# A change to a kernel

A Trainium2 kernel in Tile for eight cores. Each change is traced through the code before it is run; then its result is given, and at the end why.

## The inputs

From the reference program:

~~~python
D_MODEL = 2048
BATCH = 1
SEQ = 256
DEPTH = 1
MLSTM_WIDTH = D_MODEL // 2
MLSTM_HEADS = 4
MLSTM_V_DIM = MLSTM_WIDTH // MLSTM_HEADS
MLSTM_QK_DIM = MLSTM_V_DIM // 2
MLSTM_CHUNK = 64
CONV_WIDTH = 4
S5_WIDTH = D_MODEL - MLSTM_WIDTH
S5_GROUP = 16
S5_GROUPS = S5_WIDTH // S5_GROUP
S5_STATE = 64
DT_MIN = 1e-3
DT_MAX = 1e-1
D_MIX = MLSTM_WIDTH + S5_WIDTH
QK_COLS = 2 * MLSTM_HEADS * MLSTM_QK_DIM
V_COLS = MLSTM_HEADS * MLSTM_V_DIM
O_COLS = MLSTM_WIDTH
GATE_COLS = MLSTM_HEADS
IN_COLS = QK_COLS + V_COLS + O_COLS + 2 * GATE_COLS + S5_WIDTH
D_FF = ((8 * D_MODEL // 3 + 255) // 256) * 256
EPS = 1e-6
kernel_name = "macaron_mlstm_s5_hybrid"
~~~

The reference program's inputs, by name, type and shape, before any split over the cores:

~~~text
x: bfloat16 [1, 256, 2048]
ffn1_norm: bfloat16 [1, 2048]
ffn1_w1: bfloat16 [1, 2048, 5632]
ffn1_w3: bfloat16 [1, 2048, 5632]
ffn1_w2: bfloat16 [1, 5632, 2048]
mix_norm: bfloat16 [1, 2048]
w_in: bfloat16 [1, 2048, 4104]
conv_w: bfloat16 [1, 4, 1024]
conv_b: bfloat16 [1, 1024]
b_i: bfloat16 [1, 4]
b_f: bfloat16 [1, 4]
mlstm_norm: bfloat16 [1, 1024]
lam_re: bfloat16 [1, 64, 64]
lam_im: bfloat16 [1, 64, 64]
log_dt: bfloat16 [1, 64]
b_re: bfloat16 [1, 64, 64, 16]
b_im: bfloat16 [1, 64, 64, 16]
c_re: bfloat16 [1, 64, 16, 64]
c_im: bfloat16 [1, 64, 16, 64]
d_skip: bfloat16 [1, 64, 16]
w_glu: bfloat16 [1, 1024, 1024]
b_glu: bfloat16 [1, 1024]
w_out: bfloat16 [1, 2048, 2048]
ffn2_norm: bfloat16 [1, 2048]
ffn2_w1: bfloat16 [1, 2048, 5632]
ffn2_w3: bfloat16 [1, 2048, 5632]
ffn2_w2: bfloat16 [1, 5632, 2048]
final_norm: bfloat16 [2048]
~~~

## The kernel

This version passes the check below. Parts that the changes do not touch are left out, as marked.

~~~python
from concourse import mybir
import concourse.bass as bass
from concourse.masks import make_identity, make_upper_triangular
BF = mybir.dt.bfloat16
F32 = mybir.dt.float32
FP16 = mybir.dt.float16
G8 = [list(range(8))]
A8 = ("core_a", "core_b", "hbm")
H4 = ("core_a", "core_b")
ALU = mybir.AluOpType
AF = mybir.ActivationFunctionType
EPS = 1e-6
MAGIC = 12582912.0
DBG = False
def input_shard_spec():
    return {
        "ffn1_w1": (None, None, A8), "ffn1_w3": (None, None, A8), "ffn1_w2": (None, A8, None),
        "ffn2_w1": (None, None, A8), "ffn2_w3": (None, None, A8), "ffn2_w2": (None, A8, None),
        "b_i": (None, H4), "b_f": (None, H4), "mlstm_norm": (None, A8),
        "lam_re": (None, A8, None), "lam_im": (None, A8, None), "log_dt": (None, A8),
        "b_re": (None, A8, None, None), "b_im": (None, A8, None, None),
        "c_re": (None, A8, None, None), "c_im": (None, A8, None, None),
        "d_skip": (None, A8, None), "w_glu": (None, None, A8), "b_glu": (None, A8),
    }
def kernel(tc, ins, outs):
    nc = tc.nc
    out = outs[0]
    V, S, T, GP, SY = nc.vector, nc.scalar, nc.tensor, nc.gpsimd, nc.sync
    def dbg(name, ap, dt):
        if DBG:
            d = nc.dram_tensor("dbg_" + name, list(ap.shape), dt, kind="Internal")
            SY.dma_start(out=d.ap(), in_=ap)
    with tc.sbuf_pool(name="sb", bufs=1) as sb, tc.psum_pool(name="ps", bufs=1) as pp, \
            tc.manual_schedule(engines={mybir.EngineType.PE, mybir.EngineType.Activation, mybir.EngineType.DVE, mybir.EngineType.SP}):
        cnt = [0]
        def bank(i, shape, dt=F32):
            cnt[0] += 1
            return pp.tile(shape, dt, name=f"bk{i}_{cnt[0]}", tag=f"b{i}")
        def tl(name, shape, dt=F32, **kw):
            return sb.tile(shape, dt, name=name, **kw)
        def warm(n, b):
            pw_ = bank(b, [128, 512])
            for _ in range(n):
                T.matmul(pw_[:, 0:128], lhsT=onesb[:], rhs=onesb[:], start=True, stop=True)
        dep = mybir.DependencyInfo(mybir.DependencyClass.Sync, mybir.DependencyReason.DATA)
        chain = []
        def bulk(out_, in_, window=3, after=None):
            d = SY.dma_start(out=out_, in_=in_)
            if after is not None:
                tc.add_manual_dep(d.ins, after.ins.name, dep, reason="bulk load gate")
            if window and len(chain) >= window:
                tc.add_manual_dep(d.ins, chain[-window].ins.name, dep, reason="bulk load window")
            chain.append(d)
# ... lines 54 to 73 left out
        pid = SY.partition_id()
        hd = SY.snap(pid // 2)
        vpid = V.partition_id()
        vhd = V.snap(vpid // 2)
        vhalf = V.snap(vpid % 2)
        xown = tl("xown", [128, 2048], BF, tag="wq")[0:32, :]
        def dyn_small():
            SY.dma_start(out=xown, in_=ins["x"][0][bass.ds(pid * 32, 32), :])
            cw, cb = ins["conv_w"][0], ins["conv_b"][:, :]
            for i in range(2):
                SY.dma_start(out=prow[4 * i:4 + 4 * i, :], in_=cw[:, bass.ds(hd * 128 + 512 * i, 128)])
                SY.dma_start(out=prow[8 + i:9 + i, :], in_=cb[:, bass.ds(hd * 128 + 512 * i, 128)])
        w13t = [tl(f"w13_{c}", [128, 4, 1408], BF) for c in range(4)]
        def load_ffn(n, win, after=None, chunks=(0, 1, 2, 3), parts=(0, 1, 2)):
            w1 = ins[n + "_w1"][0].rearrange("(o p) c -> p o c", p=128)
            w3 = ins[n + "_w3"][0].rearrange("(o p) c -> p o c", p=128)
            for c in chunks:
                w = w13t[c]
                step = 2 if n == "ffn1" and c == 0 else 4
                for q in range(0, 4, step):
                    o, qs = slice(4 * c + q, 4 * c + q + step), slice(q, q + step)
                    for p_ in parts:
                        a_ = after if c == chunks[0] and p_ == parts[0] else None
                        if p_ == 0:
                            bulk(w[:, qs, 0:704], w1[:, o, :], win, a_)
                        elif p_ == 1:
                            bulk(w[:, qs, 768:1408], w3[:, o, 0:640], win, a_)
                        else:
                            bulk(w[:, qs, 704:768], w3[:, o, 640:704], win, a_)
        w2t = []
        for c in range(4):
            w2t.append(tl(f"w2_{c}", [128, 6, 512], BF))
            GP.memset(w2t[c][64:128, 5, :].bitcast(F32), 0.0)
        def load_w2(n):
            w2d = ins[n + "_w2"][0]
            for c in range(4):
                w = w2t[c]
                cs = slice(512 * c, 512 * c + 512)
                bulk(w[:, 0:5, :], w2d[0:640, cs].rearrange("(o p) c -> p o c", p=128))
                bulk(w[0:64, 5, :], w2d[640:704, cs])
            return w2t
        load_ffn("ffn1", 3, None, (0, 1))
# ... lines 116 to 175 left out
        GP.memset(Xp[:, :, :, 0:1], 0.0)
        ssq = tl("ssq", [128, 2])
        sqs = tl("sqs", [128, 2048], BF, tag="wk")
        sqs2 = tl("sqs2", [128, 2048], BF, tag="wu")
        lms = tl("lms", [128, 2])
        rst = tl("rst", [128, 2])
        dg = tl("dg", [128, 2, 128], FP16)
        pw = bank(5, [128, 512])
        for i in range(54):
            if i == 16:
                pcol = bank(7, [128, 16], BF)
                T.transpose(pcol[:], nrow1[:], idb[0:16, 0:16])
            T.matmul(pw[:, 0:128], lhsT=onesb[:], rhs=onesb[:], start=True, stop=True)
        colv = tl("colv", [128, 76])
        ssh = tl("ssh", [128, 5])
        def sq_act(t, a, b, i):
            S.activation(out=sqs[:, a:b], in_=xrow[:, t, a:b], func=AF.Square, accum_out=ssh[:, i:i + 1])
        def sq_dve(t, a, b, i):
            V.scalar_tensor_tensor(out=sqs2[:, a:b], in0=xrow[:, t, a:b], scalar=1.0, in1=xrow[:, t, a:b], op0=ALU.mult, op1=ALU.mult, accum_out=ssh[:, i:i + 1])
        sq_act(0, 0, 1024, 0)
        sq_dve(0, 1024, 2048, 1)
        V.tensor_scalar(out=colv[:, 0:16], in0=pcol[:], scalar1=1.0 / 16, scalar2=None, op0=ALU.mult)
        V.tensor_add(out=ssq[:, 0:1], in0=ssh[:, 0:1], in1=ssh[:, 1:2])
        sq_act(1, 0, 1024, 2)
        sq_dve(1, 1024, 1536, 3)
        sq_act(1, 1536, 2048, 4)
        V.tensor_reduce(out=ssq[:, 1:2], in_=ssh[:, 2:5], axis=mybir.AxisListType.X, op=ALU.add)
        for t in (0, 1):
            S.activation(out=lms[:, t:t + 1], in_=ssq[:, t:t + 1], func=AF.Ln, scale=1.0 / 2048, bias=epsc[:])
            S.activation(out=rst[:, t:t + 1], in_=lms[:, t:t + 1], func=AF.Exp, scale=-0.5)
            V.tensor_scalar(out=dg[:, t, :], in0=idf[:], scalar1=rst[:, t:t + 1], scalar2=16.0, op0=ALU.mult, op1=ALU.mult)
        res0 = tl("res0", [128, 16, 32], tag="x0")
        cbh = tl("cbh", [128, 3])
        def late_columns():
            pcol2 = bank(7, [128, 320], BF)
            T.transpose(pcol2[:, 0:48], nrow[:], idb[0:48, 0:48])
            T.transpose(pcol2[:, 48:60], prow[:], idb[0:12, 0:12])
            for i in range(2):
                T.transpose(pcol2[:, 64 + 128 * i:192 + 128 * i], cn[:, i].rearrange("p a b -> p (a b)"), idb[:])
            state["pc"] = pcol2[:, 64:320]
            V.tensor_copy(out=colv[:, 16:76], in_=pcol2[:, 0:60])
            V.tensor_scalar(out=cbh[:], in0=colv[:, 72:75], scalar1=0.5, scalar2=None, op0=ALU.mult)
            pr = bank(6, [128, 16, 32], BF)
            for o in range(16):
                T.transpose(pr[:, o, :], xown[:, o * 128:(o + 1) * 128], idb[0:32, 0:32])
            V.tensor_copy(out=res0[:], in_=pr[:])
        xT = tl("xT", [128, 4096], FP16, tag="xT")[:].rearrange("p (o t) -> p o t", o=16)
        state = {}
        pxs = [[bank(2 * b + t, [128, 4, 128]) for t in range(2)] for b in range(4)]
        for t in range(2):
            for b in range(4):
                for k in range(4):
                    T.matmul(pxs[b][t][:, k, :], lhsT=xrow[:, t, (4 * b + k) * 128:(4 * b + k + 1) * 128], rhs=dg[:, t, :], start=True, stop=True)
        def x_evac(b, t, eng):
            ts = slice(128 * t, 128 * t + 128)
            if eng is V:
                state["xev"] = V.tensor_tensor(out=xT[:, 4 * b:4 * b + 4, ts], in0=pxs[b][t][:],
                                in1=colv[:, 4 * b:4 * b + 4].unsqueeze(2).broadcast_to([128, 4, 128]), op=ALU.mult)
            else:
                for k in range(4):
                    o = 4 * b + k
                    S.activation(out=xT[:, o, ts], in_=pxs[b][t][:, k, :], func=AF.Copy, scale=colv[:, o:o + 1])
        for b, t, eng in ((0, 0, V), (1, 0, S), (0, 1, V), (1, 1, V), (2, 0, S), (2, 1, V), (3, 0, S), (3, 1, V)):
            x_evac(b, t, eng)
        V.tensor_copy(out=idh[:], in_=idb[:])
        wi = ins["w_in"][0].rearrange("(o p) c -> p o c", p=128)
        wu = tl("wu", [128, 2048], BF, tag="wu")[:].rearrange("p (o c) -> p o c", o=16)
        wq = tl("wq", [128, 2048], BF, tag="wq")[:].rearrange("p (o c) -> p o c", o=16)
        wk = tl("wk", [128, 2048], BF, tag="wk")[:].rearrange("p (o c) -> p o c", o=16)
        wvo = tl("wvo", [128, 6272], BF, tag="wvo")[:].rearrange("p (o c) -> p o c", o=16)
        def load_in(c, what, after=None):
            o = slice(4 * c, 4 * c + 4)
            if "v" in what:
                bulk(wvo[:, o, 0:256], wi[:, o, bass.ds(hd * 256 + 1024, 256)], 4, after)
                bulk(wvo[:, o, 256:384], wi[:, o, bass.ds(pid * 128 + 2048, 128)], 4)
            if "u" in what:
                with nc.allow_non_contiguous_dma(reason="gate columns"):
                    bulk(wvo[:, o, 384:392], wi[:, o, 3072:3080], 4)
                bulk(wu[:, o, :], wi[:, o, bass.ds(pid * 128 + 3080, 128)], 4)
            if "q" in what:
                bulk(wq[:, o, :], wi[:, o, bass.ds(hd * 128, 128)], 4)
                bulk(wk[:, o, :], wi[:, o, bass.ds(hd * 128 + 512, 128)], 4)
        for c, what in ((0, "uqv"), (1, "uqv"), (2, "u"), (3, "u"), (2, "q"), (3, "q")):
            load_in(c, what)
        wglu = tl("wglu", [128, 8, 128], BF)
        gbf = tl("gbf", [128, 2])
        gnh = tl("gnh", [128, 128])
        def precompute_vec():
            V.tensor_copy(out=cvec[:], in_=cvi[:])
            lf_ = tl("lf_", [128, 3, 4])
            V.tensor_copy(out=lf_[:], in_=lam[:])
            lr, li = lf_[:, 0, :], lf_[:, 1, :]
            V.tensor_copy(out=cn[:, :, 1, :], in_=cn[:, :, 0, :])
            dt = tl("dt", [128, 4])
            S.activation(out=dt[:], in_=lf_[:, 2, :], func=AF.Exp)
            ar = tl("ar", [128, 4])
            V.tensor_mul(out=ar[:], in0=lr, in1=dt[:])
            f0 = tl("f0", [128, 4])
            V.tensor_mul(out=f0[:], in0=li, in1=dt[:])
            V.tensor_scalar(out=f0[:], in0=f0[:], scalar1=0.15915494309189535, scalar2=None, op0=ALU.mult)
            rn = tl("rn", [128, 4])
            V.tensor_scalar(out=rn[:], in0=f0[:], scalar1=MAGIC, scalar2=MAGIC, op0=ALU.add, op1=ALU.subtract)
            V.tensor_sub(out=f0[:], in0=f0[:], in1=rn[:])
            mga = tl("mga", [128, 4, 5])
            V.tensor_tensor(out=mga[:], in0=ar[:].unsqueeze(2).broadcast_to([128, 4, 5]),
                            in1=cvec[:, 64:69].unsqueeze(1).broadcast_to([128, 4, 5]), op=ALU.mult)
            mg = tl("mg", [128, 4, 5])
            S.activation(out=mg[:], in_=mga[:], func=AF.Exp)
            th = tl("th", [128, 4])
            S.preload_act_table_set("silu_and_others")
            S.activation(out=th[:], in_=ar[:], func=AF.Tanh, scale=0.5)
            ph = tl("ph", [128, 576], tag="t1")[:, 0:552].rearrange("p (a b c) -> p a b c", a=2, b=4, c=69)
            V.tensor_tensor(out=ph[:, 1], in0=f0[:].unsqueeze(2).broadcast_to([128, 4, 69]),
                            in1=cvec[:].unsqueeze(1).broadcast_to([128, 4, 69]), op=ALU.mult)
            V.tensor_scalar(out=ph[:, 0], in0=ph[:, 1], scalar1=0.25, scalar2=None, op0=ALU.add)
            pr_ = tl("pr_", [128, 576], tag="t0")[:, 0:552].rearrange("p (a b c) -> p a b c", a=2, b=4, c=69)
            V.tensor_scalar(out=pr_[:], in0=ph[:], scalar1=MAGIC, scalar2=MAGIC, op0=ALU.add, op1=ALU.subtract)
            V.tensor_sub(out=ph[:], in0=ph[:], in1=pr_[:])
            sc = tl("sc", [128, 2, 4, 69])
            S.activation(out=sc[:], in_=ph[:], func=AF.Sin, scale=6.2831845)
            sh = tl("sh", [128, 4])
            S.activation(out=sh[:], in_=f0[:], func=AF.Sin, scale=3.1415925)
            state["sc"] = sc
            L = tl("L", [128, 2, 4, 5])
            for i in range(2):
                V.tensor_mul(out=L[:, i], in0=sc[:, i, :, 64:69], in1=mg[:])
            decay = tl("decay", [128, 2, 4, 64])
            V.memset(decay[:], 0.0)
            for i in range(2):
                V.tensor_scalar(out=decay[:, i, :, 1:64], in0=mg[:, :, 4:5].broadcast_to([128, 4, 63]),
                                scalar1=1.0, scalar2=None, op0=ALU.mult)
            state["decay"] = decay
            nsn = tl("nsn", [128, 4, 64])
            V.tensor_scalar(out=nsn[:], in0=sc[:, 1, :, 0:64], scalar1=-1.0, scalar2=None, op0=ALU.mult)
            state["nsn"] = nsn
            rot = tl("rot", [128, 3, 4, 64], BF)
            V.tensor_copy(out=rot[:, 0:2], in_=sc[:, :, :, 0:64])
            V.tensor_copy(out=rot[:, 2], in_=nsn[:])
            state["rot"] = rot
            a_ = tl("a_", [128, 4])
            t1 = tl("t1", [128, 4])
            V.tensor_scalar(out=t1[:], in0=th[:], scalar1=-1.0, scalar2=1.0, op0=ALU.mult, op1=ALU.add)
            V.reciprocal(out=t1[:], in_=t1[:])
            V.scalar_tensor_tensor(out=a_[:], in0=th[:], scalar=2.0, in1=t1[:], op0=ALU.mult, op1=ALU.mult)
            V.tensor_mul(out=a_[:], in0=a_[:], in1=sc[:, 0, :, 65])
            t2 = tl("t2", [128, 4])
            V.scalar_tensor_tensor(out=t2[:], in0=sh[:], scalar=-2.0, in1=sh[:], op0=ALU.mult, op1=ALU.mult)
            V.tensor_add(out=a_[:], in0=a_[:], in1=t2[:])
            b_ = L[:, 1, :, 1]
            dn = tl("dn", [128, 4])
            V.tensor_mul(out=dn[:], in0=lr, in1=lr)
            V.tensor_mul(out=t1[:], in0=li, in1=li)
            V.tensor_add(out=dn[:], in0=dn[:], in1=t1[:])
            V.reciprocal(out=dn[:], in_=dn[:])
            w = tl("w", [128, 2, 4])
            V.tensor_mul(out=w[:, 0], in0=a_[:], in1=lr)
            V.tensor_mul(out=t1[:], in0=b_, in1=li)
            V.tensor_add(out=w[:, 0], in0=w[:, 0], in1=t1[:])
            V.tensor_mul(out=w[:, 1], in0=b_, in1=lr)
            V.tensor_mul(out=t1[:], in0=a_[:], in1=li)
            V.tensor_sub(out=w[:, 1], in0=w[:, 1], in1=t1[:])
            for i in range(2):
                V.tensor_mul(out=w[:, i], in0=w[:, i], in1=dn[:])
            W = tl("W", [128, 2, 4, 4])
# ... lines 340 to 350 left out
            bb = [bf[:, i].unsqueeze(1).broadcast_to([128, 4, 4, 16]) for i in range(2)]
            q1 = tl("q1", [128, 576], tag="t2")[:, 0:256].rearrange("p (a b c) -> p a b c", a=4, b=4, c=16)
            q2 = tl("q2", [128, 576], tag="t3")[:, 0:256].rearrange("p (a b c) -> p a b c", a=4, b=4, c=16)
            for ri, (x0, y0, x1, y1, op) in enumerate(((0, 0, 1, 1, ALU.subtract), (0, 1, 1, 0, ALU.add))):
# ... lines 355 to 385 left out
        def precompute_k():
            c0 = state["c0"]
            pk = bank(4, [128, 4, 128])
            for d in range(4):
                for j in range(4):
                    for ri in range(2):
                        T.matmul(pk[:, d, 32 * j:32 * j + 32], lhsT=Bd[:, d, ri, 128 * j:128 * j + 128],
                                 rhs=c0[:, ri, 32 * j:32 * j + 32], start=ri == 0, stop=ri == 1)
            Tm = tl("Tm", [128, 4, 128], BF)
            V.scalar_tensor_tensor(out=Tm[:, 0, :], in0=idf[:], scalar=colv[:, 75:76], in1=pk[:, 0, :], op0=ALU.mult, op1=ALU.add)
            S.activation(out=Tm[:, 1:4, :], in_=pk[:, 1:4, :], func=AF.Copy)
            state["Tm"] = Tm
        def bt_transposes():
            state["pb"] = [bank(5 + h, [128, 4, 128], BF) for h in range(2)]
            for h in range(2):
                for e in range(2):
                    for ri in range(2):
                        for j in range(4):
                            T.transpose(state["pb"][h][32 * j:32 * j + 32, 2 * e + ri, :], Bd[:, 2 * h + e, ri, 160 * j:160 * j + 32], idb[:],
                                        tile_position=(0, 32 * j))
        def bt_evac(h, cp):
            for j in range(4):
                p_ = slice(32 * j, 32 * j + 32)
                cp(out=Bt[p_, 2 * h:2 * h + 2, :, j, :], in_=state["pb"][h][p_].rearrange("p (e r) s -> p e r s", r=2))
        precompute_vec()
        def ffn_w13_chunk(psf, w, c, xr):
            if c < 3:
                for kk in (0, 2):
                    for f in range(6):
                        for q in range(2):
                            mm13(psf, w, c, kk + q, f, xr)
            else:
                for f in (5, 0, 1, 2, 3, 4):
                    for kk in range(4):
                        mm13(psf, w, c, kk, f, xr)
        def mm13(psf, w, c, kk, f, xr):
            k = 4 * c + kk
            x_ = xr(k)
            if f < 5:
                T.matmul(psf[f][:, 0, :], lhsT=w[:, kk, 128 * f:128 * f + 128], rhs=x_, start=k == 0, stop=k == 15, skip_group_check=True)
                T.matmul(psf[f][:, 1, :], lhsT=w[:, kk, 768 + 128 * f:896 + 128 * f], rhs=x_, start=False, stop=k == 15, skip_group_check=True)
            else:
                T.matmul(psf[5][:, 0, :], lhsT=w[:, kk, 640:768], rhs=x_, start=k == 0, stop=k == 15, skip_group_check=True)
# ... lines 429 to 432 left out
            def finish():
                if pend:
                    pt, f, s, h3 = pend.pop()
                    V.tensor_mul(out=g[pt, f, :], in0=s[pt, :], in1=h3)
# ... lines 437 to 456 left out
        YB = ((6, 7), (0, 1), (2, 3), (4, 5))
        yst = {}
        def y_evac(out_, in_, scale, eng):
            if eng is V:
                V.tensor_scalar(out=out_, in0=in_, scalar1=scale, scalar2=None, op0=ALU.mult)
            else:
                S.activation(out=out_, in_=in_, func=AF.Copy, scale=scale)
# ... lines 464 to 492 left out
        class Exchange:
            def __init__(self, n, cc, sem0, res, gcol, do_ag):
                self.n, self.cc, self.sem0, self.res, self.gcol, self.do_ag = n, cc, sem0, res, gcol, do_ag
                self.dt = FP16 if n == "a" else BF
                self.units = [(0, 4), (4, 4), (8, 4)] + ([(12, 2), (14, 2)] if n == "c" else [(12, 4)])
                self.nu = len(self.units)
                self.rr = [self.region(rall_, u).bitcast(self.dt).rearrange("p (r f) -> p r f", r=8) for u in range(self.nu)]
                self.xn = None
                self.inc = {}
                self.sq = {}
                if do_ag:
                    self.ag = [self.region(agall, u).bitcast(self.dt).rearrange("p (s k t) -> p s k t", s=8, t=32) for u in range(self.nu)]
                    self.rall = tl(f"rall{n}", [128, 8, 32])
            def region(self, buf, u):
                k0, nk = self.units[u]
                return buf[:, 256 * k0:256 * (k0 + nk)]
            def shared(self):
                return [self.rall[:]]
            def send(self, c, ys):
                self.inc[c] = self.cc.remote_dma_broadcast_einops(
                    self.rr[c], ys.rearrange("p s k t -> p s (k t)"), remote_sem=self.cc.sems[self.sem0 + c],
                    rearrange="R p S f -> S p R f")
            def reduce(self, c, on_dve=False):
                n = self.n
                k0, nk = self.units[c]
                ks = slice(k0, k0 + nk)
                if c == 0:
                    self.xn = tl(f"xn{n}", [128, 16, 32], tag="x0" if n == "b" else "x1")
                self.cc.wait_inc(self.cc.sems[self.sem0 + c], self.inc[c], acquire=[self.rr[c]])
                if on_dve:
                    psm = tl(f"red{n}{c}", [128, 4, 32], tag="red")[:, 0:nk, :]
                    V.tensor_reduce(out=psm.rearrange("p k t -> p (k t)"), in_=self.rr[c].rearrange("p r f -> p f r"), axis=mybir.AxisListType.X, op=ALU.add)
                else:
                    psm = bank(6, [128, nk, 32])[:]
                    for r in range(8):
                        T.matmul(psm.rearrange("p k t -> p (k t)"), lhsT=idh[:] if self.dt is FP16 else idb[:], rhs=self.rr[c][:, r, :], start=r == 0, stop=r == 7)
                xn = self.xn[:, ks, :]
                V.tensor_add(out=xn, in0=psm, in1=self.res()[:, ks, :])
                if self.do_ag:
                    xg = tl(f"xg{n}{c}", [128, nk, 32], self.dt, tag=f"xg{c}")
                    self.lastx = V.tensor_tensor(out=xg[:], in0=xn, in1=colv[:, self.gcol + k0:self.gcol + k0 + nk].unsqueeze(2).broadcast_to([128, nk, 32]), op=ALU.mult)
                    self.inc[self.nu + c] = self.cc.remote_dma_broadcast_einops(
                        self.ag[c].rearrange("p s k t -> p s (k t)"), xg[:].rearrange("p k t -> p (k t)"),
                        remote_sem=self.cc.sems[self.sem0 + self.nu + c], repeat="R p f -> S p R f")
                sq = tl(f"sq{n}{c}", [128, nk, 32], BF, tag=f"sq{c}")
                S.activation(out=sq[:], in_=xn, func=AF.Square)
                self.sq[c] = sq
            def ss(self, cs):
                if 0 in cs:
                    self.pss = bank(7, [128, 32])
                for c in cs:
                    for k in range(4):
                        T.matmul(self.pss[:], lhsT=onesb[:], rhs=self.sq[c][:, k, :], start=c == 0 and k == 0, stop=c == 3 and k == 3)
                if 3 in cs:
                    n = self.n
                    lm = tl(f"lm{n}", [128, 32], tag="lm")
                    S.activation(out=lm[:], in_=self.pss[:], func=AF.Ln, scale=1.0 / 2048, bias=epsc[:])
                    self.r = tl(f"r{n}", [128, 32], tag="rown")
                    S.activation(out=self.r[:], in_=lm[:], func=AF.Exp, scale=-0.5)
                    if self.do_ag:
                        self.inc["r"] = self.cc.remote_dma_broadcast_einops(
                            self.rall[:], self.r[:], remote_sem=self.cc.sems[self.sem0 + 2 * self.nu], repeat="R p f -> S p R f")
            def xr(self, c):
                self.cc.wait_inc(self.cc.sems[self.sem0 + self.nu + c], self.inc[self.nu + c], acquire=[self.ag[c]])
            def rb(self):
                self.cc.wait_inc(self.cc.sems[self.sem0 + 2 * self.nu], self.inc["r"], acquire=[self.rall[:]])
                return self.rall[:].rearrange("p r f -> p (r f)")
        yall = tl("yall", [128, 8, 256], BF)[:]
        rca = tl("rca", [128, 8, 1])
        ex1 = Exchange("a", None, 0, lambda: res0, 16, True)
        ex2 = Exchange("b", None, 10, lambda: ex1.xn, 32, True)
        ex3 = Exchange("c", None, 19, lambda: ex2.xn, 48, True)
        with tc.collective(replica_groups=G8, shared_outs=[rall_[:], agall[:], yall, rca[:]] + ex1.shared() + ex2.shared() + ex3.shared(), sems=30) as cc:
            ex1.cc = ex2.cc = ex3.cc = cc
            psf = [bank(i, [128, 2, 256]) for i in range(6)]
            for c in range(4):
                if c == 2:
                    late_columns()
                    precompute_c()
                ffn_w13_chunk(psf, w13t[c], c, lambda k: xT[:, k, :])
            g = ffn_act(psf, None, "a")
            def emit_w2(w2, g):
                def f_(py, c, dks):
                    fs = (5, 0, 1, 2, 3, 4)
                    order = [(f, dk) for f in fs for dk in dks] if c == 0 else [(f, dk) for dk in dks for f in fs]
                    first = {0, 2, 3} if len(dks) == 2 else {0, 2}
                    for f, dk in order:
                        T.matmul(py[dk], lhsT=w2[c][:, f, 128 * dk:128 * dk + 128], rhs=g[:, f, :],
                                 start=f == 5 and dk in first, stop=f == 4, skip_group_check=True)
                return f_
            def exchange_y(n, ex, emit, scale, fill=None, early=None):
                yst[n] = tl("ys" + n, [128, 4096], ex.dt, tag="xT")
                lag = 2 if early is None else 3
                for c in range(4):
                    if c >= lag:
                        ex.reduce(c - lag, early is None)
                        if fill:
                            fill(c - lag)
                    if n == "c" and c == 3:
                        y_last(n, ex, emit, scale)
                    else:
                        ex.send(c, y_chunk(n, c, emit, scale, early))
                for c in range(4 - lag, 3):
                    ex.reduce(c, n == "a")
            state["xc"] = {}
            def xcopy(c):
                ex1.xr(c)
                xc = tl(f"xc{c}", [128, 1152], FP16, tag=f"t{1 + c}")[:, 0:1024].rearrange("p (k t) -> p k t", k=4)
                state["last"] = V.tensor_copy(out=xc.rearrange("p k (s t) -> p k s t", t=32), in_=ex1.ag[c].rearrange("p s k t -> p k s t"))
                state["xc"][c] = xc
            exchange_y("a", ex1, emit_w2(w2a, g), 0.5, lambda c: xcopy(0) if c == 1 else None)
            qkb = bank(0, [128, 2, 256])
            ug_ = bank(1, [128, 512])
            pu = ug_[:, 0:256]
            pg = ug_[:, 256:272].rearrange("p (t g) -> p t g", t=2)
            pv = [bank(2 + t, [128, 384]) for t in range(2)]
            def proj(c, what):
                xc = state["xc"][c]
                for w_ in what:
                    for kk in range(4):
                        k = 4 * c + kk
                        x_ = xc[:, kk, :]
                        if w_ == "u":
                            T.matmul(pu, lhsT=wu[:, k, :], rhs=x_, start=k == 0, stop=k == 15, skip_group_check=True)
                        elif w_ == "q":
                            T.matmul(qkb[:, 0, :], lhsT=wq[:, k, :], rhs=x_, start=k == 0, stop=k == 15, skip_group_check=True)
                        elif w_ == "k":
                            T.matmul(qkb[:, 1, :], lhsT=wk[:, k, :], rhs=x_, start=False, stop=k == 15, skip_group_check=True)
                        elif w_ == "g":
                            for t in range(2):
                                T.matmul(pg[:, t, :], lhsT=xc[:, kk, 128 * t:128 * t + 128], rhs=wvo[:, k, 384:392], start=False, stop=k == 15,
                                         skip_group_check=True)
                        else:
                            t = "01ab cd".index(w_) % 2 if w_ in "01ab" else "cd".index(w_)
                            cs = slice(0, 384) if w_ in "01" else slice(0, 256) if w_ in "ab" else slice(256, 384)
                            T.matmul(pv[t][:, cs], lhsT=xc[:, kk, 128 * t:128 * t + 128], rhs=wvo[:, k, cs], start=k == 0, stop=k == 15, skip_group_check=True)
            S.preload_act_table_set("natural_log_exp_and_others")
            xcopy(1)
            proj(0, "ugqk01")
            ex1.reduce(3, True)
            precompute_k()
            bt_transposes()
            load_in(2, "v", ex1.lastx)
            load_in(3, "v")
            bulk(wglu[:], ins["w_glu"][0].rearrange("(o p) c -> p o c", p=128))
            wo = tl("wo", [128, 5120], BF, tag="Bd")[:, 0:4096].rearrange("p (i d) -> p i d", i=2)
            bulk(wo[:, 0, :], ins["w_out"][0][bass.ds(pid * 128, 128), :])
            bulk(wo[:, 1, :], ins["w_out"][0][bass.ds(pid * 128 + 1024, 128), :])
            ex1.ss((0, 1, 2, 3))
            bt_evac(0, V.tensor_copy)
            bt_evac(1, S.copy)
            proj(1, "ugqk01")
            xcopy(2)
            xcopy(3)
            load_ffn("ffn2", 3, state["last"], (0,), (0,))
            sm = bank(5, [128, 16])
            proj(2, "u")
            rbm = ex1.rb()
            for t in range(2):
                T.matmul(sm[:, t:t + 1], lhsT=rbm[0:1, 128 * t:128 * t + 128], rhs=onesf[0:1, 0:1], start=True, stop=True)
            proj(2, "g")
            proj(3, "ug")
            rcol = tl("rcol", [128, 2])
            V.tensor_copy(out=rcol[:], in_=sm[:, 0:2])
            u_sb = tl("u_sb", [128, 4, 64], BF)
            V.tensor_tensor(out=u_sb[:], in0=pu.rearrange("p (c s) -> p s c", s=4), in1=rbm.rearrange("p (c s) -> p s c", s=4), op=ALU.mult)
            gsel = tl("gsel", [128, 2, 8])
            for t in range(2):
                V.tensor_scalar(out=gsel[:, t, :], in0=pg[:, t, :], scalar1=rcol[:, t:t + 1], scalar2=None, op0=ALU.mult)
            lic = tl("lic", [128, 2])
            fc = tl("fc", [128, 2])
            V.tensor_scalar(out=fc[:], in0=gsel[:, :, bass.ds(vhd + 4, 1)].rearrange("p a b -> p (a b)"), scalar1=gbf[:, 1:2], scalar2=None, op0=ALU.add)
            na = tl("na", [128, 2])
            V.scalar_tensor_tensor(out=na[:], in0=fc[:], scalar=-1.0, in1=fc[:], op0=ALU.mult, op1=ALU.min)
            ef = tl("ef", [128, 2])
            S.activation(out=ef[:], in_=na[:], func=AF.Exp)
            l1 = tl("l1", [128, 2])
            S.activation(out=l1[:], in_=ef[:], func=AF.Ln, bias=onesf[:, 0:1])
            S.preload_act_table_set("gelu_apprx_tanh_and_others")
            V.tensor_scalar(out=lic[:], in0=gsel[:, :, bass.ds(vhd, 1)].rearrange("p a b -> p (a b)"), scalar1=gbf[:, 0:1], scalar2=None, op0=ALU.add)
            rcolh = tl("rcolh", [128, 2])
            V.tensor_scalar(out=rcolh[:], in0=rcol[:], scalar1=0.5, scalar2=None, op0=ALU.mult)
            lf = tl("lf", [128, 2])
            V.scalar_tensor_tensor(out=lf[:], in0=fc[:], scalar=0.0, in1=l1[:], op0=ALU.min, op1=ALU.subtract)
            pe_ = bank(4, [128, 2, 4, 64])
            Tm, dgw = state["Tm"], state["dgw"]
            def emit_e(ri):
                for j in range(4):
                    for s in range(4):
                        T.matmul(pe_[:, ri, j, :], lhsT=Bt[:, 3 - s, ri, j, :], rhs=u_sb[:, s, :], start=s == 0, stop=s == 3)
            proj(2, "q")
            emit_e(0)
            emit_e(1)
            proj(2, "k")
            proj(3, "q")
            T.matmul(sm[:, 2:3], lhsT=triu[:], rhs=lf[:, 0:1], start=True, stop=True)
            T.matmul(sm[:, 3:4], lhsT=triu[:], rhs=lf[:, 1:2], start=True, stop=False)
            T.matmul(sm[:, 3:4], lhsT=onesf[:], rhs=lf[:, 0:1], start=False, stop=True)
            proj(3, "k")
            sc, nsn, decay, rot = state["sc"], state["nsn"], state["decay"], state["rot"]
            cosb = sc[:, 0, :, 0:64].unsqueeze(1).broadcast_to([128, 2, 4, 64])
            sin_, nsin = sc[:, 1, :, 0:64], nsn[:]
            za = tl("za", [128, 1152], BF, tag="t0")[:, 0:512].rearrange("p (a b c) -> p a b c", a=2, b=4)
            zb = tl("zb", [128, 1152], BF, tag="t1")[:, 0:512].rearrange("p (a b c) -> p a b c", a=2, b=4)
            zz = tl("zz", [128, 1152], BF, tag="t2")[:, 0:512]
            xa = za.rearrange("p a b c -> p (a b c)")[:, 0:504].rearrange("p (a b c) -> p a b c", a=2, b=4)
            xb = zb.rearrange("p a b c -> p (a b c)")[:, 0:504].rearrange("p (a b c) -> p a b c", a=2, b=4)
            V.tensor_tensor(out=za[:], in0=pe_[:], in1=cosb, op=ALU.mult)
            V.tensor_tensor(out=zb[:, 0], in0=pe_[:, 1], in1=sin_, op=ALU.mult)
            V.tensor_tensor(out=zb[:, 1], in0=pe_[:, 0], in1=nsin, op=ALU.mult)
            V.tensor_add(out=za[:], in0=za[:], in1=zb[:])
            Fc = tl("Fc", [128, 2])
            V.tensor_copy(out=Fc[:], in_=sm[:, 2:4])
            ac = tl("ac", [128, 2])
            V.tensor_sub(out=ac[:], in0=lic[:], in1=Fc[:])
            V.tensor_tensor(out=qkp[:, 0, 3:259], in0=qkb[:, 0, :], in1=rbm, op=ALU.mult)
            V.tensor_tensor(out=qkp[:, 1, 3:259], in0=qkb[:, 1, :], in1=rbm, op=ALU.mult)
            pcv = [bank(4, [128, 256]), bank(0, [128, 256])]
            pa = bank(6, [1, 256])
            xq = tl("xq", [128, 2, 256], BF)
            thq = tl("thq", [128, 2, 256], BF)
            qk = tl("qk", [128, 2, 256], BF)
            def conv(i):
                for j in range(4):
                    T.matmul(pcv[i][:], lhsT=dgw[:, 4 * i + j, :], rhs=qkp[:, i, j:j + 256], start=j == 0, stop=j == 3)
            conv(0)
            for t in range(2):
                T.matmul(pa[:, 128 * t:128 * t + 128], lhsT=ac[:, t:t + 1], rhs=idf[:], start=True, stop=True)
            conv(1)
            for i in range(2):
                S.activation(out=xq[:, i, :], in_=pcv[i][:], func=AF.Identity, bias=colv[:, 72 + i:73 + i])
                S.activation(out=thq[:, i, :], in_=pcv[i][:], func=AF.Tanh, scale=0.5, bias=cbh[:, i:i + 1])
            V.tensor_tensor_scan(out=zz, data0=decay[:].rearrange("p a b c -> p (a b c)"),
                                 data1=za.rearrange("p a b c -> p (a b c)"), initial=0.0, op0=ALU.mult, op1=ALU.add)
            zv = zz.rearrange("p (a b c) -> p a b c", a=2, b=4)
            rc = rot[:, 0].unsqueeze(1).broadcast_to([128, 2, 4, 64])[:, :, :, 0:63]
            V.tensor_tensor(out=xa[:], in0=zv[:, :, :, 0:63], in1=rc, op=ALU.mult)
            V.tensor_tensor(out=xb[:, 0], in0=zv[:, 1, :, 0:63], in1=rot[:, 2, :, 0:63], op=ALU.mult)
            V.tensor_tensor(out=xb[:, 1], in0=zv[:, 0, :, 0:63], in1=rot[:, 1, :, 0:63], op=ALU.mult)
            V.tensor_add(out=Xp[:, :, :, 1:64], in0=xa[:], in1=xb[:])
            proj(2, "0")
            pM = bank(1, [128, 384])
            T.matmul(pM[:, 0:128], lhsT=idb[:], rhs=cmask[:], start=True, stop=False, skip_group_check=True)
            T.matmul(pM[:, 256:384], lhsT=idb[:], rhs=cmask[:], start=False, stop=False, skip_group_check=True)
            mrow = tl("mrow", [1, 256])
            V.tensor_tensor_scan(out=mrow[:], data0=pa[:], data1=nrowc[:], initial=0.0, op0=ALU.max, op1=ALU.max)
            mt = tl("mt", [128, 2])
            py = bank(7, [128, 4, 64])
            for s in range(4):
                for s0 in range(s + 1):
                    T.matmul(py[:, s, :], lhsT=Tm[:, s - s0, :], rhs=u_sb[:, s0, :], start=s == 0 and s0 == 0, stop=False, skip_group_check=True)
            proj(2, "1")
            for s in range(4):
                for ri in range(2):
                    for j in range(4):
                        T.matmul(py[32 * j:32 * j + 32, s, :], lhsT=Cz[:, s, ri, j, :], rhs=Xp[:, ri, j, :], start=False, stop=ri == 1,
                                 tile_position=(0, 32 * j), skip_group_check=True)
            T.matmul(pM[:, 0:256], lhsT=onesf[0:1, :], rhs=mrow[:], start=False, stop=True, skip_group_check=True)
            T.matmul(pM[:, 256:384], lhsT=onesf[0:1, :], rhs=mrow[:, 128:256], start=False, stop=True, skip_group_check=True)
            for t in range(2):
                T.matmul(sm[:, 4 + t:5 + t], lhsT=mrow[:, 128 * t:128 * t + 128], rhs=onesf[0:1, 0:1], start=True, stop=True)
            ysb = tl("ysb", [128, 256], BF)
            state["gelu"] = S.activation(out=ysb[:].rearrange("p (c s) -> p s c", s=4), in_=py[:], func=AF.Gelu_apprx_tanh)
            S.preload_act_table_set("exp_and_others")
            yinc = cc.remote_dma_broadcast_einops(yall, ysb[:], remote_sem=cc.sems[9], repeat="R p f -> S p R f")
            load_ffn("ffn2", 3, state["gelu"], (0,), (1, 2))
            load_ffn("ffn2", 3, None, (1,), (0,))
            V.tensor_add(out=mt[:], in0=sm[:, 4:6], in1=Fc[:])
            Dm = tl("Dm", [128, 384])
            S.activation(out=Dm[:, 0:256], in_=pM[:, 0:256], func=AF.Exp, scale=-1.0, bias=ac[:, 0:1])
            S.activation(out=Dm[:, 256:384], in_=pM[:, 256:384], func=AF.Exp, scale=-1.0, bias=ac[:, 1:2])
            for i in range(2):
                V.scalar_tensor_tensor(out=qk[:, i, :], in0=thq[:, i, :], scalar=1.0, in1=xq[:, i, :], op0=ALU.add, op1=ALU.mult)
            proj(3, "ab")
            pS = bank(4, [128, 384])
            T.matmul(pS[:, 0:256], lhsT=qk[:, 1, 0:128], rhs=qk[:, 0, :], start=True, stop=True)
            T.matmul(pS[:, 256:384], lhsT=qk[:, 1, 128:256], rhs=qk[:, 0, 128:256], start=True, stop=True)
            Pm = tl("Pm", [128, 384], BF)
            V.scalar_tensor_tensor(out=Pm[:], in0=pS[:], scalar=0.25 * 128.0 ** -0.5, in1=Dm[:], op0=ALU.mult, op1=ALU.mult)
            em = tl("em", [128, 2])
            S.activation(out=em[:], in_=mt[:], func=AF.Exp, scale=-1.0)
            for t in range(2):
                S.activation(out=vsb[:, t, 0:256], in_=pv[t][:, 0:256], func=AF.Copy, scale=rcol[:, t:t + 1])
            tho = tl("tho", [128, 2, 128])
            og = tl("og", [128, 2, 128])
            for t, (a, b) in enumerate(((0, 0), (1, 0), (2, 1))):
                T.matmul(sm[:, 6 + min(t, 1):7 + min(t, 1)], lhsT=Pm[:, 128 * a:128 * a + 128], rhs=vsb[:, b, 256:257], start=t < 2, stop=t != 1, skip_group_check=True)
            pN = [bank(0 + t, [128, 256]) for t in range(2)]
            T.matmul(pN[0][:], lhsT=Pm[:, 0:128], rhs=vsb[:, 0, 0:256], start=True, stop=True)
            T.matmul(pN[1][:], lhsT=Pm[:, 128:256], rhs=vsb[:, 0, 0:256], start=True, stop=False)
            T.matmul(pN[1][:], lhsT=Pm[:, 256:384], rhs=vsb[:, 1, 0:256], start=False, stop=True)
            proj(3, "cd")
            warm(4, 6)
            ssn = tl("ssn", [128, 2])
            sqj = tl("sqj", [128, 256], BF)
            sqk = tl("sqk", [128, 256], BF)
            den = tl("den", [128, 2])
            dnm = tl("dnm", [128, 2])
            vv = tl("vv", [128, 2])
            V.scalar_tensor_tensor(out=dnm[:], in0=sm[:, 6:8], scalar=-1.0, in1=em[:], op0=ALU.mult, op1=ALU.max)
            V.tensor_tensor(out=den[:], in0=sm[:, 6:8], in1=dnm[:], op=ALU.max)
            V.scalar_tensor_tensor(out=vv[:], in0=den[:], scalar=EPS, in1=den[:], op0=ALU.mult, op1=ALU.mult)
            S.activation(out=sqj[:], in_=pN[0][:], func=AF.Square, accum_out=ssn[:, 0:1])
            S.activation(out=sqk[:], in_=pN[1][:], func=AF.Square, accum_out=ssn[:, 1:2])
            V.scalar_tensor_tensor(out=vv[:], in0=ssn[:], scalar=1.0 / 256, in1=vv[:], op0=ALU.mult, op1=ALU.add)
            fac = tl("fac", [128, 2])
            GP.tensor_tensor(out=fac[:], in0=vv[:], in1=mhalf[:], op=ALU.pow)
            for t in range(2):
                S.activation(out=tho[:, t, :], in_=pv[t][:, 256:384], func=AF.Tanh, scale=rcolh[:, t:t + 1])
            for t in range(2):
                V.scalar_tensor_tensor(out=og[:, t, :], in0=tho[:, t, :], scalar=1.0, in1=gnh[:], op0=ALU.add, op1=ALU.mult)
            yh = tl("yh", [128, 256])
            V.tensor_scalar(out=yh[:], in0=ysb[:], scalar1=0.5, scalar2=None, op0=ALU.mult)
            cc.wait_inc(cc.sems[9], yinc, acquire=[yall])
            pz = bank(4, [128, 256])
            for r in range(8):
                T.matmul(pz[:], lhsT=wglu[:, r, :], rhs=yall[:, r, :], start=r == 0, stop=r == 7)
            tz = tl("tz", [128, 576], tag="t2")[:, 0:256]
            S.activation(out=tz[:], in_=pz[:], func=AF.Tanh, scale=0.5, bias=cbh[:, 2:3])
            hm = tl("hm", [128, 2, 128], BF)
            pT = bank(5, [128, 256], BF)
            hT = tl("hT", [128, 2, 256], BF)
            for t in range(2):
                V.scalar_tensor_tensor(out=hm[:, t, :], in0=pN[t][:, bass.ds(vhalf * 128, 128)], scalar=fac[:, t:t + 1], in1=og[:, t, :], op0=ALU.mult, op1=ALU.mult)
                T.transpose(pT[:, 128 * t:128 * t + 128], hm[:, t, :], idb[:])
            V.tensor_copy(out=hT[:, 0, :], in_=pT[:])
            V.scalar_tensor_tensor(out=hT[:, 1, :], in0=tz[:], scalar=1.0, in1=yh[:], op0=ALU.add, op1=ALU.mult)
            warm(5, 7)
            def emit_wo(o, c, dk, i):
                D = 4 * c + dk
                T.matmul(o, lhsT=wo[:, i, 128 * D:128 * D + 128], rhs=hT[:, i, :], start=i == 0 and dk % 2 == 0, stop=i == 1, skip_group_check=True)
            early = {}
            for c in (0,):
                early[c] = [bank(YB[c][i], [128, 2, 256]) for i in range(2)]
                for dk in range(4):
                    emit_wo(early[c][dk // 2][:, dk % 2, :], c, dk, 0)
            dbg("hT", hT[:], BF)
            dbg("xn1", ex1.xn[:], F32)
            exchange_y("b", ex2, emit_wo, 1.0, None, early)
            load_ffn("ffn2", 3, ex2.lastx, (1,), (1, 2))
            load_ffn("ffn2", 3, None, (2, 3))
            w2b = load_w2("ffn2")
            psf = [bank(i, [128, 2, 256]) for i in range(6)]
            for c in range(4):
                ex2.xr(c)
                ffn_w13_chunk(psf, w13t[c], c, lambda k, c=c: ex2.ag[c][:, :, k - 4 * c, :])
                if c == 0:
                    ex2.reduce(3)
                    S.preload_act_table_set("natural_log_exp_and_others")
                if c == 1:
                    ex2.ss((0, 1, 2, 3))
                    S.preload_act_table_set("silu_and_others")
            rbf = ex2.rb()
            rb2 = tl("rb2", [128, 256], tag="rb")
# ... lines 847 to 851 left out
            def ss_col(u):
                for k in range(ex3.units[u][1]):
                    for a in range(4):
                        T.matmul(pfin[32 * a:32 * a + 32, :], lhsT=ex3.sq[u][:, k, :], rhs=onesb[:, 0:1], start=u == 0 and k == 0,
                                 stop=u == 4 and k == 1, tile_position=(0, 32 * a), skip_group_check=True)
# ... lines 857 to 886 left out
            for h in range(2):
                V.scalar_tensor_tensor(out=rtmp[:, h], in0=rca[:, 4 * h:4 * h + 4, :].rearrange("p r f -> p (r f)"), scalar=1.0, in1=mask4[:],
                                       op0=ALU.mult, op1=ALU.mult, accum_out=rsel[:, h:h + 1])
        osb = tl("osb", [128, 4096], BF, tag="xT")[:].rearrange("p (h d) -> p h d", h=2)
        for c, h, eng in ((0, 0, V), (2, 0, S), (0, 1, V), (2, 1, S), (1, 0, V), (1, 1, V), (3, 1, S), (3, 0, V)):
            ds = slice(512 * c, 512 * c + 512)
            src = po[c, h][:, h if c < 3 else 0].rearrange("p a b -> p (a b)")
            if eng is V:
                V.tensor_scalar(out=osb[:, h, ds], in0=src, scalar1=rsel[:, h:h + 1], scalar2=None, op0=ALU.mult)
            else:
                S.activation(out=osb[:, h, ds], in_=src, func=AF.Copy, scale=rsel[:, h:h + 1])
            SY.dma_start(out=out[0][128 * h:128 * h + 128, ds], in_=osb[:, h, ds])
~~~

## The check

Each version is built for the chip and then run in the instruction-level simulator with its race detector on. The run must end, and the outputs must be finite and agree with the reference within bounds. A version can fail by a data race, a semaphore race, a deadlock, NaN or inf, wrong values, a read of memory that it has not written, or a refusal by the build. The simulator fills memory that was never written with NaN and refuses most reads of bytes that still belong to an earlier tile. Tile gives a tile its slot at its first write; tiles of one tag take their slots in the order in which the code first writes them, while other ready work may be reordered; a deadlock over slots is found when the kernel is built.

## Change 1, to the kernel above

~~~diff
--- before.py
+++ after.py
@@ -253,9 +253,9 @@
                     bulk(wvo[:, o, 384:392], wi[:, o, 3072:3080], 4)
                 bulk(wu[:, o, :], wi[:, o, bass.ds(pid * 128 + 3080, 128)], 4)
             if "q" in what:
-                bulk(wq[:, o, :], wi[:, o, bass.ds(hd * 128, 128)], 4)
+                bulk(wq[:, o, :], wi[:, o, bass.ds(hd * 128, 128)], 4, after)
                 bulk(wk[:, o, :], wi[:, o, bass.ds(hd * 128 + 512, 128)], 4)
-        for c, what in ((0, "uqv"), (1, "uqv"), (2, "u"), (3, "u"), (2, "q"), (3, "q")):
+        for c, what in ((0, "uqv"), (1, "uqv"), (2, "u"), (3, "u"), (2, "q")):
             load_in(c, what)
         wglu = tl("wglu", [128, 8, 128], BF)
         gbf = tl("gbf", [128, 2])
@@ -632,7 +632,8 @@
             ex1.reduce(3, True)
             precompute_k()
             bt_transposes()
-            load_in(2, "v", ex1.lastx)
+            load_in(3, "q", ex1.lastx)
+            load_in(2, "v")
             load_in(3, "v")
             bulk(wglu[:], ins["w_glu"][0].rearrange("(o p) c -> p o c", p=128))
             wo = tl("wo", [128, 5120], BF, tag="Bd")[:, 0:4096].rearrange("p (i d) -> p i d", i=2)
@@ -641,16 +642,15 @@
             ex1.ss((0, 1, 2, 3))
             bt_evac(0, V.tensor_copy)
             bt_evac(1, S.copy)
-            proj(1, "ugqk01")
+            proj(1, "ugqk")
             xcopy(2)
             xcopy(3)
             load_ffn("ffn2", 3, state["last"], (0,), (0,))
             sm = bank(5, [128, 16])
-            proj(2, "u")
+            proj(2, "ug")
             rbm = ex1.rb()
             for t in range(2):
                 T.matmul(sm[:, t:t + 1], lhsT=rbm[0:1, 128 * t:128 * t + 128], rhs=onesf[0:1, 0:1], start=True, stop=True)
-            proj(2, "g")
             proj(3, "ug")
             rcol = tl("rcol", [128, 2])
             V.tensor_copy(out=rcol[:], in_=sm[:, 0:2])
@@ -694,7 +694,7 @@
             sin_, nsin = sc[:, 1, :, 0:64], nsn[:]
             za = tl("za", [128, 1152], BF, tag="t0")[:, 0:512].rearrange("p (a b c) -> p a b c", a=2, b=4)
             zb = tl("zb", [128, 1152], BF, tag="t1")[:, 0:512].rearrange("p (a b c) -> p a b c", a=2, b=4)
-            zz = tl("zz", [128, 1152], BF, tag="t2")[:, 0:512]
+            zz = tl("zz", [128, 4096], BF, tag="xT")[:, 0:512]
             xa = za.rearrange("p a b c -> p (a b c)")[:, 0:504].rearrange("p (a b c) -> p a b c", a=2, b=4)
             xb = zb.rearrange("p a b c -> p (a b c)")[:, 0:504].rearrange("p (a b c) -> p a b c", a=2, b=4)
             V.tensor_tensor(out=za[:], in0=pe_[:], in1=cosb, op=ALU.mult)
@@ -715,9 +715,10 @@
             def conv(i):
                 for j in range(4):
                     T.matmul(pcv[i][:], lhsT=dgw[:, 4 * i + j, :], rhs=qkp[:, i, j:j + 256], start=j == 0, stop=j == 3)
-            conv(0)
+            proj(1, "0")
             for t in range(2):
                 T.matmul(pa[:, 128 * t:128 * t + 128], lhsT=ac[:, t:t + 1], rhs=idf[:], start=True, stop=True)
+            conv(0)
             conv(1)
             for i in range(2):
                 S.activation(out=xq[:, i, :], in_=pcv[i][:], func=AF.Identity, bias=colv[:, 72 + i:73 + i])
@@ -741,12 +742,12 @@
             for s in range(4):
                 for s0 in range(s + 1):
                     T.matmul(py[:, s, :], lhsT=Tm[:, s - s0, :], rhs=u_sb[:, s0, :], start=s == 0 and s0 == 0, stop=False, skip_group_check=True)
-            proj(2, "1")
             for s in range(4):
                 for ri in range(2):
                     for j in range(4):
                         T.matmul(py[32 * j:32 * j + 32, s, :], lhsT=Cz[:, s, ri, j, :], rhs=Xp[:, ri, j, :], start=False, stop=ri == 1,
                                  tile_position=(0, 32 * j), skip_group_check=True)
+            proj(1, "1")
             T.matmul(pM[:, 0:256], lhsT=onesf[0:1, :], rhs=mrow[:], start=False, stop=True, skip_group_check=True)
             T.matmul(pM[:, 256:384], lhsT=onesf[0:1, :], rhs=mrow[:, 128:256], start=False, stop=True, skip_group_check=True)
             for t in range(2):
@@ -763,6 +764,7 @@
             S.activation(out=Dm[:, 256:384], in_=pM[:, 256:384], func=AF.Exp, scale=-1.0, bias=ac[:, 1:2])
             for i in range(2):
                 V.scalar_tensor_tensor(out=qk[:, i, :], in0=thq[:, i, :], scalar=1.0, in1=xq[:, i, :], op0=ALU.add, op1=ALU.mult)
+            proj(2, "1")
             proj(3, "ab")
             pS = bank(4, [128, 384])
             T.matmul(pS[:, 0:256], lhsT=qk[:, 1, 0:128], rhs=qk[:, 0, :], start=True, stop=True)
~~~

### Trace

1. The diff, hunk by hunk.
 - `load_in`: the `wq` bulk gains `after`; the up-front list loses `(3, "q")`, so `wq[:, 12:16, :]` and `wk[:, 12:16, :]` are not loaded there.
 - After `bt_transposes()`: `load_in(3, "q", ex1.lastx)`, then `load_in(2, "v")` without a gate.
 - `proj(1, "ugqk01")` becomes `proj(1, "ugqk")` (banks 0 and 1; `pv` in banks 2 and 3 is put off); `proj(2, "g")` joins `proj(2, "u")` ahead of the `sm` matmuls.
 - `zz` moves from tag `t2` to tag `xT`, shape [128, 4096] BF.
 - `proj(1, "0")` takes the place of `conv(0)`, which now follows the two `pa` matmuls (banks 2, 6, 4).
 - `proj(2, "1")` leaves the gap between the `Tm` and `Cz` matmuls; `proj(1, "1")` comes after the `Cz` matmuls.
 - `proj(2, "1")` comes after the `qk` products, before `proj(3, "ab")`.

2. Is every chunk of `wq` and `wk` loaded before it is read? Up front: c=0 and c=1 through "uqv", c=2 through `(2, "q")`. Chunk 3 comes from `load_in(3, "q", ex1.lastx)`, with `o = slice(12, 16)`. Its readers are `proj(3, "q")` and `proj(3, "k")`, k = 12..15, written after `emit_e`. The write precedes the read in program order, so Tile records a read-after-write edge. Both halves are covered: the "q" branch issues `wk` as well.

3. `after` is a new operand of the `wq` bulk. Its position is `bulk(out_, in_, window=3, after=None)`, so `4, after` fits. The early calls pass None. `ex1.lastx` is assigned in `reduce` under `if self.do_ag`, and ex1 has `do_ag` True; the value at this point is from `ex1.reduce(3, True)`, a few lines earlier. The edge is DVE to SP and points backward.

4. Can the shifted bulk order lock SP? Each window edge points to `chain[-window]`, a DMA issued earlier on the same SP stream, so removing two entries and adding them later only renames which earlier DMA is awaited. Apart from the moved chunk 3 loads of `wq` and `wk`, the SP instructions behind the gate were behind a `lastx` gate before too, at `load_in(2, "v", ex1.lastx)`. What `lastx` needs is `rr[3]`, `res0` and `colv`; none is filled by the moved loads. The now ungated `load_in(2, "v")` follows the gated DMA on SP, and it writes `wvo[:, 8:12]`, bytes for which no other tile appears in the printed lines after chunk 0. No cycle arises.

5. Are slots of `wq`/`wk` affected? `xown` (tag `wq`) and `sqs` (tag `wk`) are displaced by the chunk 0 writes, as those are still the first writes. The chunk 3 write goes into the live tile. If dependencies were judged on the whole tile, it would wait for `proj(0, "q")`, which is earlier on PE and waits for nothing from chunk 3.

6. The lifetime of `xc[1]` is the dangerous part. `xcopy(c)` uses tag `t{1+c}`: xc0 in t1, xc1 in t2, xc2 in t3, xc3 in t4. Formerly the last reader of xc1 was `proj(1, "ugqk01")`, and `zz` then took t2. Now `proj(1, "0")` reads xc1 before the scan in the text, but `proj(1, "1")` reads it after the scan and after `Xp` is made. Had `zz` stayed in t2, the scan would wait for `proj(1, "1")`, while the `Cz` matmuls ahead of it on PE wait for `Xp`, hence for `zz`: a cycle. Does the diff avoid it? Yes: `tag="xT"`. The next printed user of t2 is `tz`, written after `pz`, well below `proj(1, "1")`. t0 (`za`) and t1 (`zb`) are unaffected; xc0 is finished by `proj(0, "ugqk01")`.

7. Who holds `xT` when the scan writes `zz`? Printed order of tag `xT`: the `xT` tile, `ysa` (`tl("ys" + n, [128, 4096], ex.dt, tag="xT")`), now `zz`, then the b exchange's tile, the c exchange's tile and `osb`. `xT` is read by ffn1, which ended earlier. `ysa` is read by `ex.send(c, y_chunk(...))`, c = 0..3, all inside `exchange_y("a", ...)`. y_chunk is left out; its result is handed to those sends only in the printed lines. So every accessor of `ysa` precedes the scan, and the release edge runs backward from the four remote DMAs to DVE. `reduce(3, True)` has in any case already waited for the increments of send 3.

8. After `zz`: its readers are the three `V.tensor_tensor` on `zv`. The b tile is first written in `exchange_y("b", ...)`, whose chunks come after `hT`. The release is therefore met, whichever engine `y_evac` uses. Size: 4096 × 2 = 8192 bytes equals `ysa` in FP16, so the slot does not grow; t2 keeps 576 × 4 = 2304 bytes. The slice `[:, 0:512]` gives the scan the same dense bf16 output as before.

9. Accumulation in bank 2 (`pv[0]`): `proj(0, "0")` with k = 0 has `start`, then k = 1..3; `proj(1, "0")` adds k = 4..7 over columns 0:384; `proj(2, "0")` adds 8..11; `proj(3, "ab")` adds 12..15 on 0:256 and `proj(3, "cd")` on 256:384. Bank 3 (`pv[1]`): chunk 0, then `proj(1, "1")`, then `proj(2, "1")`, then "b" and "d". For "1", `"01ab cd".index("1") % 2` is 1, and "b" at index 3 gives 1. All sixteen k appear once per column, and only k = 0 starts. The Trainium skill's PSUM page says a `first_mm` clears the whole bank on its quadrants; no other start hits banks 2 and 3 meanwhile, since the intervening tiles are in banks 0, 1, 4, 5, 6 and 7.

10. Are `pv` readers still behind the sums? `vsb` is filled from `pv[t][:, 0:256]` after `proj(3, "ab")`, which now directly follows `proj(2, "1")`. `tho` reads 256:384 after `proj(3, "cd")`. Nothing in between reads a partial sum.

11. The gates: `proj(2, "ug")` writes `pg` in bank 1 with `start=False`; the bits were cleared by `pu`'s k = 0 start in `proj(0, "u")`, before the first "g". Gate columns of chunk 2 come with `(2, "u")`. The total for `pg` is complete at `proj(3, "ug")`, and `gsel` follows. `sm` takes bank 5 from `pb[0]`, which `bt_evac(0, ...)` has read; `proj(2, "g")` does not touch bank 5.

12. `conv(0)` after the `pa` matmuls: `pcv[0]` takes bank 4 from `pe_`, whose readers `za` and `zb` are earlier; `pa` takes bank 6 from `pb[1]`, read by `bt_evac(1, S.copy)`. `pa` needs `ac` and `idf`, neither of which comes from `conv`. The DVE order puts `ac` before the `qkp` products, so PE waiting for `ac` first blocks nothing. `conv(1)` takes bank 0 after both `qkb` reads. First-write order within each bank tag is unchanged.

13. New PE neighbours: `proj(1, "0")` waits for `xc[1]` and `wvo` chunk 1, both long since written. `proj(2, "1")` sits behind `pM`, `sm` and the gelu region, and needs `wvo` chunk 2 from SP; that DMA waits only for `lastx` and earlier DMAs. No DVE or ACT instruction ahead of these points needs a later PE result.

14. Weighing: no fault stands. The riskiest new access is the late read of xc1 in `proj(1, "1")` with the scan ahead of it; it is closed by `zz = tl("zz", [128, 4096], BF, tag="xT")`, with `ysa`'s accessors all earlier. Residual doubt lies in left-out lines that might use tag `xT` or `t2`, and in the release of a remote DMA's source. The forecast is a pass.

Verdict before the run: it passes the check (chance of passing: 89 in 100).

### Result

The version passed the check.

## Why change 1 passed

A near version deadlocked:

~~~text
concourse.bass_interp.DeadlockException: Deadlock detected!
Tile zz_1182 (needed by I-1217, InstTensorScalarPtr from kernel.py::726) is waiting for a slot of tag 't2' of pool 'sb' (bufs=1); all of that tag's slots are held by xc1_902.
If the tiles on a line above must be live at the same time, raise bufs= for their tag or give some of them another tag.
Core 0, ins I-1218, InstTensorTensor from kernel.py::730 deadlocked waiting for instruction I-1217, InstTensorScalarPtr from kernel.py::726 to complete in instruction I-1218
[cut]
~~~

From that version to this one:

~~~diff
--- before.py
+++ after.py
@@ -695,5 +695,5 @@
             za = tl("za", [128, 1152], BF, tag="t0")[:, 0:512].rearrange("p (a b c) -> p a b c", a=2, b=4)
             zb = tl("zb", [128, 1152], BF, tag="t1")[:, 0:512].rearrange("p (a b c) -> p a b c", a=2, b=4)
-            zz = tl("zz", [128, 1152], BF, tag="t2")[:, 0:512]
+            zz = tl("zz", [128, 4096], BF, tag="xT")[:, 0:512]
             xa = za.rearrange("p a b c -> p (a b c)")[:, 0:504].rearrange("p (a b c) -> p a b c", a=2, b=4)
             xb = zb.rearrange("p a b c -> p (a b c)")[:, 0:504].rearrange("p (a b c) -> p a b c", a=2, b=4)
~~~

The riskiest place is the lifetime of `xc1`. `xcopy(1)` puts it in tag `t2`, and pool `sb` has `bufs=1`. The change puts off its last reader to `proj(1, "1")`, which is written after the `Cz` matmuls. Those matmuls read `Xp`, which comes from `xa` and `xb`, which read `zz`.

If `zz` wants `t2`, the scan that first writes it waits for `xc1` to be released. The release needs `proj(1, "1")`. That stands behind the `Cz` matmuls on PE, whose order is fixed by `manual_schedule`, and they wait for `Xp` and so for `zz`. The near version shows this: `zz_1182` waits for a slot of `t2` "held by xc1_902", and the next instruction, an InstTensorTensor, waits for I-1217. Counted from the diff's hunk headers, line 726 is the scan and line 730 the first product on `zv`.

The only differing line is `zz = tl("zz", [128, 4096], BF, tag="xT")[:, 0:512]`. By then the holder of `xT` is the tile of `exchange_y("a", ...)`, whose four sends are all written earlier, so its release needs nothing after the scan. The next `t2` tile, `tz`, is written after `pz`, below `proj(1, "1")`. In the kernel before the change, `t2` was safe for `zz` because `proj(1, "ugqk01")` finished with `xc1` before the scan. The slot rule comes from the message and Tile's pool.

On a chip. No chip run of this version is shown, and a pass in the simulator leaves that open.

The trace in hindsight. The forecast was right, and step 6 decided it: it traced the cycle that the near version then showed, and named the tag that breaks it.

Step 7 is right that every accessor of `ysa` precedes the scan, but false where it adds, as further support, "`reduce(3, True)` has in any case already waited for the increments of send 3". `wait_inc` by default executes nothing; in `reduce(3, True)` it is the later `V.tensor_reduce` of `rr[3]` that waits for the count. That count is of pushes arriving at this core, so it does not show that this core's source has been read. The release edge alone carries the argument.

Step 7 also rested on left-out `y_chunk`. The pass settles the doubt of step 14 about `xT`, `t2` and the remote source's release, for the simulator.

Recounted: 8192 bytes, 2304 bytes and the sixteen k per `pv` column hold.

To carry over. When a change puts off a matmul that reads a tile in a one-slot tag, find the next tile of that tag and check whether its first write must finish before an earlier instruction on the same in-order engine can run; if so, raise `bufs=` for the tag or give the new tile another tag whose holder is already done.
